# A change to a kernel

A Trainium2 kernel in Tile for eight cores. Each change is traced through the code before it is run; then its result is given, and at the end why.

## The reference

~~~python
import jax, jax.numpy as jnp
from jax import lax
import numpy as np
D_MODEL = 1024
BATCH = 1
SEQ = 1024
DEPTH = 2
N_MIXERS = 2
RMS_EPS = 1e-6
SB_HEADS = 8
SB_HEAD_DIM = D_MODEL // SB_HEADS
SB_WIDTH = SB_HEADS * SB_HEAD_DIM
Q_BLOCK = 128
HG_HEAD_K = 128
HG_HEADS = D_MODEL // HG_HEAD_K
HG_HEAD_V = D_MODEL // HG_HEADS
HG_KEY_WIDTH = HG_HEADS * HG_HEAD_K
HG_VALUE_WIDTH = HG_HEADS * HG_HEAD_V
CHUNK = 64
kernel_name = "hybrid_stickbreaking_hgrn2_trunk"
def rms_norm(x, gain):
    xf = x.astype(jnp.float32)
    y = xf * lax.rsqrt(jnp.mean(xf * xf, axis=-1, keepdims=True) + RMS_EPS)
    return (y * gain.astype(jnp.float32)).astype(x.dtype)
def split_heads(t, n_heads):
    b, s, _ = t.shape
    return t.reshape(b, s, n_heads, -1).transpose(0, 2, 1, 3)
def merge_heads(t):
    b, h, s, d = t.shape
    return t.transpose(0, 2, 1, 3).reshape(b, s, h * d)
def stick_breaking_attention(q, k, v):
    seq = q.shape[2]
    scale = q.shape[-1] ** -0.5
    outs = []
    for blk in range(seq // Q_BLOCK):
        start = blk * Q_BLOCK
        end = start + Q_BLOCK
        qb = q[:, :, start:end]
        kb = k[:, :, :end]
        vb = v[:, :, :end]
        z = jnp.einsum('bhtd,bhsd->bhts', qb, kb).astype(jnp.float32) * scale
        t_idx = start + jnp.arange(Q_BLOCK)[:, None]
        s_idx = jnp.arange(end)[None, :]
        causal = s_idx < t_idx
        log_beta = jax.nn.log_sigmoid(z)
        log_skip_j = jnp.where(causal, jax.nn.log_sigmoid(-z), 0.0)
        log_skip = lax.cumsum(log_skip_j, axis=3, reverse=True) - log_skip_j
        weights = jnp.where(causal, jnp.exp(log_beta + log_skip), 0.0)
        outs.append(jnp.einsum('bhts,bhsd->bhtd', weights.astype(vb.dtype), vb))
    return jnp.concatenate(outs, axis=2)
def hgrn2_chunkwise(q, log_f, k, i):
    b, h, s, dk = q.shape
    dv = i.shape[-1]
    n = s // CHUNK
    def to_chunks(a):
        return a.astype(jnp.float32).reshape(b, h, n, CHUNK, a.shape[-1]).transpose(2, 0, 1, 3, 4)
    qc, gc, kc, ic = to_chunks(q), to_chunks(log_f), to_chunks(k), to_chunks(i)
    incl = jnp.tril(jnp.ones((CHUNK, CHUNK), dtype=bool))[None, None, :, :, None]
    def step(state, xs):
        qb, gb, kb, ib = xs
        g_cum = jnp.cumsum(gb, axis=2)
        rel = g_cum[:, :, :, None, :] - g_cum[:, :, None, :, :]
        decay = jnp.exp(jnp.where(incl, rel, -jnp.inf))
        scores = jnp.einsum('bhtd,bhsd,bhtsd->bhts', qb, kb, decay)
        o_intra = jnp.einsum('bhts,bhsv->bhtv', scores, ib)
        o_inter = jnp.einsum('bhtd,bhdv->bhtv', qb * jnp.exp(g_cum), state)
        g_last = g_cum[:, :, -1:, :]
        new_state = (jnp.exp(g_last[:, :, 0, :])[..., None] * state
                     + jnp.einsum('bhsd,bhsv->bhdv', kb * jnp.exp(g_last - g_cum), ib))
        return new_state, o_intra + o_inter
    state0 = jnp.zeros((b, h, dk, dv), jnp.float32)
    _, oc = lax.scan(step, state0, (qc, gc, kc, ic))
    return oc.transpose(1, 2, 0, 3, 4).reshape(b, h, s, dv).astype(i.dtype)
def stick_breaking_layer(h, norm_gain, w_in, q_gain, k_gain, w_out):
    u = rms_norm(h, norm_gain)
    proj = u @ w_in
    q, k, v, gate = jnp.split(proj, 4, axis=-1)
    q = rms_norm(split_heads(q, SB_HEADS), q_gain)
    k = rms_norm(split_heads(k, SB_HEADS), k_gain)
    v = split_heads(v, SB_HEADS)
    o = merge_heads(stick_breaking_attention(q, k, v))
    return (o * jax.nn.silu(gate)) @ w_out
def hgrn2_layer(h, norm_gain, w_in, o_gain, w_out, lower_bound):
    u = rms_norm(h, norm_gain)
    proj = u @ w_in
    q, f_pre, i, gate = jnp.split(
        proj, [HG_KEY_WIDTH, 2 * HG_KEY_WIDTH, 2 * HG_KEY_WIDTH + HG_VALUE_WIDTH], axis=-1)
    q = split_heads(jax.nn.silu(q), HG_HEADS)
    f_pre = split_heads(f_pre, HG_HEADS).astype(jnp.float32)
    lb = lower_bound.astype(jnp.float32).reshape(HG_HEADS, 1, HG_HEAD_K)
    log_f = jnp.logaddexp(jnp.log(lb), jnp.log1p(-lb) + jax.nn.log_sigmoid(f_pre))
    k_in = -jnp.expm1(log_f)
    o = hgrn2_chunkwise(q, log_f, k_in, split_heads(i, HG_HEADS))
    o = merge_heads(rms_norm(o, o_gain))
    return (o * jax.nn.silu(gate)) @ w_out
def setup_float32(seed: int = 0) -> dict:
    key = jax.random.key(0)
    ks = jax.random.split(key, 12)
    n_a = (DEPTH + 1) // 2
    n_b = DEPTH // 2
    def normal(k, shape, scale):
        return jax.random.normal(k, shape, jnp.float32) * scale
    return {
        "x": normal(ks[0], (BATCH, SEQ, D_MODEL), 1.0),
        "sb_norm": 1.0 + normal(ks[1], (n_a, D_MODEL), 0.02),
        "sb_w_in": normal(ks[2], (n_a, D_MODEL, 4 * SB_WIDTH), D_MODEL ** -0.5),
        "sb_q_gain": 1.0 + normal(ks[3], (n_a, SB_HEAD_DIM), 0.02),
        "sb_k_gain": 1.0 + normal(ks[4], (n_a, SB_HEAD_DIM), 0.02),
        "sb_w_out": normal(ks[5], (n_a, SB_WIDTH, D_MODEL), SB_WIDTH ** -0.5),
        "hg_norm": 1.0 + normal(ks[6], (n_b, D_MODEL), 0.02),
        "hg_w_in": normal(ks[7], (n_b, D_MODEL, 2 * HG_KEY_WIDTH + 2 * HG_VALUE_WIDTH), D_MODEL ** -0.5),
        "hg_o_gain": 1.0 + normal(ks[8], (n_b, HG_HEAD_V), 0.02),
        "hg_w_out": normal(ks[9], (n_b, HG_VALUE_WIDTH, D_MODEL), HG_VALUE_WIDTH ** -0.5),
        "hg_lb_logits": normal(ks[10], (DEPTH, HG_KEY_WIDTH), 0.1),
    }
def reference_float32(x, sb_norm, sb_w_in, sb_q_gain, sb_k_gain, sb_w_out,
              hg_norm, hg_w_in, hg_o_gain, hg_w_out, hg_lb_logits):
    lb_p = jax.nn.softmax(hg_lb_logits.astype(jnp.float32), axis=0)
    lb_table = jnp.cumsum(lb_p, axis=0) - lb_p[0]
    h = x
    for layer in range(DEPTH):
        j = layer // N_MIXERS
        if layer % N_MIXERS == 0:
            h = h + stick_breaking_layer(h, sb_norm[j], sb_w_in[j], sb_q_gain[j],
                                         sb_k_gain[j], sb_w_out[j])
        else:
            h = h + hgrn2_layer(h, hg_norm[j], hg_w_in[j], hg_o_gain[j], hg_w_out[j],
                                lb_table[layer])
    return h
_drawn_inputs = setup_float32
def setup_float32(seed=0):
    import zlib
    import numpy as np
    out = dict(_drawn_inputs(seed))
    spreads = {}
    factors = {'sb_norm': 4.118,
     'sb_q_gain': 8.0,
     'sb_k_gain': 8.0,
     'hg_norm': 3.879,
     'hg_o_gain': 5.51,
     'hg_lb_logits': 8.0}
    for name, (base, spread) in spreads.items():
        noise = np.random.default_rng([zlib.crc32(name.encode()), seed]).standard_normal(out[name].shape)
        drawn = base * np.exp(spread * noise) if base else spread * noise
        out[name] = __import__('jax').numpy.asarray(drawn.astype(out[name].dtype))
    for name, factor in factors.items():
        out[name] = (out[name] * factor).astype(out[name].dtype)
    return out
def setup_inputs():
    return {k: jnp.asarray(v).astype(jnp.bfloat16) for k, v in setup_float32(0).items()}
def reference(**inputs):
    out = reference_float32(**{k: v.astype(jnp.float32) for k, v in inputs.items()})
    return jax.tree.map(lambda v: v.astype(jnp.bfloat16), out)
~~~

## The kernel

This version passes the check below. Lines that stand in the diff are not repeated here, as marked.

~~~python
import contextlib
import numpy as np
import ml_dtypes
import concourse.bass as bass
from concourse import mybir
# ... lines 6 to 23 stand in the diff
    m = np.zeros((128, len(LEVELS), 64), np.float32)
    s = np.arange(128)
    for li, b in enumerate(LEVELS):
# ... lines 27 to 114 stand in the diff
            inc = cc.remote_dma_broadcast_einops(dst, src, remote_sem=s, repeat="R p f -> S p R f")
            cc.wait_inc(s, inc, acquire=[dst])
        def rstd(ss, n, cols, tag):
            m = wk.tile([128, cols], F32, name="rm" + tag)
            dve.tensor_scalar(m[:], ss, 1.0 / n, EPS, ALU.mult, ALU.add)
# ... lines 120 to 174 stand in the diff
            P = wk.tile([128, SEQ + 1], F32, name="P")
            w = wk.tile([128, SEQ], BF, name="w")
            wT = wk.tile([128, SEQ], BF, name="wT")
            dve.memset(P[:, L:L + 1], 1.0)
            parts = [(s, min(512, L - s)) for s in range(0, L, 512)][::-1]
            for s, n in parts:
                z = pZ.tile([128, 512], F32, name="z", tag="Z")
                last = s + n == L
                pe.matmul(z[:, 0:n], lhsT=qT[:, L - 128:L], rhs=kT[:, s:s + n], start=True, stop=not last)
                if last:
                    pe.matmul(z[:, n - 128:n], lhsT=IB[:], rhs=NEG[:], start=False, stop=True)
                act.activation(C[:, s:s + n], z[:, 0:n], AF.Sigmoid, scale=-scale)
                cr = C[:, s:s + n][:, ::-1]
# ... lines 188 to 193 stand in the diff
                pw = pT.tile([128, 512], BF, name="pw", tag="T")
                for i in range(0, n, 128):
                    pe.transpose(pw[:, i:i + 128], w[:, s + i:s + i + 128], IB[:])
# ... lines 197 to 270 stand in the diff
                    qv = QK[:, 0, sl].rearrange("p (n c b) -> p n c b", c=2, b=b)
                    pe.matmul(ps[c][:, l, :], lhsT=QK[:, 1, sl], rhs=qv[:, :, 1, :], start=True, stop=True)
                n = PT // (2 * b)
                tv = T[l][:].rearrange("p (n c) -> p n c", c=2)
# ... lines 275 to 298 stand in the diff
                        dve.scalar_tensor_tensor(Sn[:], S[g % 2][:], T[7][:, c:c + 1], pU[:], ALU.mult, ALU.add)
# ... lines 300 to 333 stand in the diff
~~~

## The check

Each version is built for the chip and then run in the instruction-level simulator with its race detector on. The run must end, and the outputs must be finite and agree with the reference within bounds. A version can fail by a data race, a semaphore race, a deadlock, NaN or inf, wrong values, a read of memory that it has not written, or a refusal by the build. The simulator fills memory that was never written with NaN and refuses most reads of bytes that still belong to an earlier tile. Tile gives a tile its slot at its first write; tiles of one tag take their slots in the order in which the code first writes them, while other ready work may be reordered; a deadlock over slots is found when the kernel is built. The race detector takes semaphore waits and drains, with what follows from them, as order. Queue order serves between TensorE's matmuls and transposes, except in the row-tile case below; on another engine it does not order a compute instruction's write after an earlier compute instruction's read, whatever the distance. It also counts as data races, when nothing orders them, two engines on one PSUM bank and 32-partition quadrant, reads included; two matmuls from different row tiles of one tiling mode into one bank and quadrant; and two Pool instructions in which different Q7 cores both read or both write the same 16 partitions, the cores being counted from each operand's start partition. A wait on an engine's compute instruction covers its earlier compute instructions. Most reads of SBUF or PSUM bytes last written under another tensor's name are refused, padding included.

## Change 1, to the kernel above

~~~diff
--- before.py
+++ after.py
@@ -6,18 +6,19 @@
 BF = mybir.dt.bfloat16
 F32 = mybir.dt.float32
 F16 = mybir.dt.float16
+U16 = mybir.dt.uint16
 ALU = mybir.AluOpType
 AF = mybir.ActivationFunctionType
 NPBF = ml_dtypes.bfloat16
 EPS = 1e-6
 SEQ = 1024
 LEVELS = (1, 2, 4, 8, 16, 32, 64)
+PIECES = ((0, 2), (2, 2), (4, 2), (6, 1), (7, 1))
 def input_shard_spec():
     eight = ("core_a", "core_b", "hbm")
     return {
         "sb_w_out": (None, None, eight),
         "hg_w_out": (None, None, eight),
-        "hg_norm": (None, eight),
         "hg_lb_logits": (None, eight),
     }
 def level_masks():
@@ -27,88 +28,81 @@
         odd = np.concatenate([np.arange(o, o + b) for o in range(b, 128, 2 * b)])
         m[:, li, :] = (s[:, None] // b + 1 == odd[None, :] // b) & ((s[:, None] // b) % 2 == 0)
     return m.reshape(128, -1)
+def interleave(*streams):
+    left = [[s, n, 0] for s, n in streams]
+    while left:
+        left.sort(key=lambda e: (e[2] + 0.5) / e[1])
+        e = left[0]
+        e[2] += 1
+        try:
+            next(e[0])
+        except StopIteration:
+            left.remove(e)
 def kernel(tc, ins, outs):
     nc = tc.nc
     out = outs[0]
     pe, act, dve, pool, sp = nc.tensor, nc.scalar, nc.vector, nc.gpsimd, nc.sync
-    NP = 4
-    PT = SEQ // NP
-    NB = PT // 128
     with contextlib.ExitStack() as st:
         cst = st.enter_context(tc.sbuf_pool(name="cst", bufs=1))
         big = st.enter_context(tc.sbuf_pool(name="big", bufs=1))
         wk = st.enter_context(tc.sbuf_pool(name="wk", bufs=2))
-        pA = st.enter_context(tc.psum_pool(name="pA", bufs=2))
-        pZ = st.enter_context(tc.psum_pool(name="pZ", bufs=2))
-        pT = st.enter_context(tc.psum_pool(name="pT", bufs=2))
-        pO = st.enter_context(tc.psum_pool(name="pO", bufs=2))
+        pA = st.enter_context(tc.psum_pool(name="pA", bufs=1))
+        pZ = st.enter_context(tc.psum_pool(name="pZ", bufs=1))
+        pT = st.enter_context(tc.psum_pool(name="pT", bufs=1))
+        pO = st.enter_context(tc.psum_pool(name="pO", bufs=1))
+        pX = st.enter_context(tc.psum_pool(name="pX", bufs=2))
+        pY = st.enter_context(tc.psum_pool(name="pY", bufs=2))
         def const(name, arr, eng, dt):
             t = cst.tile(list(arr.shape), dt, name=name)
             eng.dma_start(out=t[:], in_=nc.inline_tensor(arr, name="tab_" + name)[:])
             return t
         pid = sp.partition_id()
-        apid = act.partition_id()
         x = ins["x"][0]
-        xt = big.tile([128, 1024], BF, name="xt")
-        sp.dma_start(out=xt[:], in_=x[bass.ds(pid * 128, 128), :])
+        xt = [big.tile([128, 1024], BF, name="xt%d" % b, tag="xt%d" % (b % 6)) for b in range(8)]
         eye = np.eye(128, dtype=np.float32)
-        I16 = const("I16", eye.astype(np.float16), act, F16)
-        gx = cst.tile([128, 8], BF, name="gx")
-        act.dma_start(out=gx[:], in_=ins["sb_norm"][0].rearrange("(k p) -> p k", p=128))
-        W1 = big.tile([128, 8, 512], BF, name="W1")
-        w1v = ins["sb_w_in"][0].rearrange("(k p) c -> p k c", p=128)
-        for j in range(4):
-            (sp if j % 2 == 0 else act).dma_start(
-                out=W1[:, :, j * 128:(j + 1) * 128],
-                in_=w1v[:, :, bass.ds((pid if j % 2 == 0 else apid) * 128 + j * 1024, 128)])
-        I32 = const("I32", eye, act, F32)
-        IB = const("IB", eye.astype(NPBF), act, BF)
+        IB = const("IB", eye.astype(NPBF), sp, BF)
+        G = cst.tile([32, 128], BF, name="G")
+        dve.memset(G[:], 0.0)
+        act.dma_start(out=G[0:8, :], in_=ins["sb_norm"][0].rearrange("(k p) -> k p", p=128))
+        act.dma_start(out=G[8:16, :], in_=ins["hg_norm"][0].rearrange("(k p) -> k p", p=128))
+        act.dma_start(out=G[16:17, :], in_=ins["sb_q_gain"][:, :])
+        act.dma_start(out=G[17:18, :], in_=ins["sb_k_gain"][:, :])
+        act.dma_start(out=G[18:19, :], in_=ins["hg_o_gain"][:, :])
+        act.dma_start(out=G[19:21, :], in_=ins["hg_lb_logits"][:, :])
+        sp.dma_start(out=xt[0][:], in_=x[0:128, :])
+        W1r = big.tile([128, 8, 4, 128], BF, name="W1r", tag="Wr")
+        w1v = ins["sb_w_in"][0].rearrange("(k p) (j c) -> p k j c", p=128, j=4)
+        for k in range(8):
+            sp.dma_start(out=W1r[:, k], in_=w1v[:, k, :, bass.ds(pid * 128, 128)])
+        for b in range(1, 8):
+            sp.dma_start(out=xt[b][:], in_=x[b * 128:b * 128 + 128, :])
         neg = np.where(np.arange(128)[None, :] >= np.arange(128)[:, None], -1e30, 0.0)
-        NEG = const("NEG", neg.astype(np.float32).astype(NPBF), act, BF)
-        gqk = cst.tile([128, 2], BF, name="gqk")
-        act.dma_start(out=gqk[:, 0:1], in_=ins["sb_q_gain"].rearrange("a p -> p a"))
-        act.dma_start(out=gqk[:, 1:2], in_=ins["sb_k_gain"].rearrange("a p -> p a"))
-        gn = cst.tile([128, 2], BF, name="gn")
-        act.dma_start(out=gn[:, 0:1], in_=ins["hg_norm"].rearrange("a p -> p a"))
-        act.dma_start(out=gn[:, 1:2], in_=ins["hg_o_gain"].rearrange("a p -> p a"))
-        lg = cst.tile([128, 2], BF, name="lg")
-        act.dma_start(out=lg[:], in_=ins["hg_lb_logits"].rearrange("a p -> p a"))
+        NEG = const("NEG", neg.astype(np.float32).astype(NPBF), sp, BF)
         xc = big.tile([128, 8, 128], BF, name="xc")
         sp.dma_start(out=xc[:], in_=x.rearrange("(b p) d -> p b d", p=128)[:, :, bass.ds(pid * 128, 128)])
         Wo1 = big.tile([128, 8, 128], BF, name="Wo1")
         sp.dma_start(out=Wo1[:], in_=ins["sb_w_out"][0].rearrange("(k p) c -> p k c", p=128))
-        W2 = big.tile([128, 8, 512], BF, name="W2")
-        w2v = ins["hg_w_in"][0].rearrange("(k p) c -> p k c", p=128)
-        for j in range(4):
-            sp.dma_start(out=W2[:, :, j * 128:(j + 1) * 128], in_=w2v[:, :, bass.ds(pid * 128 + j * 1024, 128)])
+        W2r = big.tile([128, 8, 4, 128], BF, name="W2r", tag="Wr")
+        w2v = ins["hg_w_in"][0].rearrange("(k p) (j c) -> p k j c", p=128, j=4)
+        for k in range(8):
+            sp.dma_start(out=W2r[:, k], in_=w2v[:, k, :, bass.ds(pid * 128, 128)])
+        LM = const("LM", level_masks().astype(NPBF), sp, BF)
         Wo2 = big.tile([128, 8, 128], BF, name="Wo2")
         sp.dma_start(out=Wo2[:], in_=ins["hg_w_out"][0].rearrange("(k p) c -> p k c", p=128))
-        LM = const("LM", level_masks().astype(NPBF), sp, BF)
         mh = cst.tile([128, 8], F32, name="mh")
         dve.memset(mh[:], -0.5)
         onesb = cst.tile([128, 1], BF, name="onesb")
         dve.memset(onesb[:], 1.0)
         ones32 = cst.tile([128, 128], F32, name="ones32")
         dve.memset(ones32[:], 1.0)
-        gqkf = cst.tile([128, 2], F32, name="gqkf")
-        dve.tensor_copy(gqkf[:], gqk[:])
-        gnf = cst.tile([128, 2], F32, name="gnf")
-        dve.tensor_copy(gnf[:], gn[:])
-        ld = cst.tile([128, 2], F32, name="ld")
-        dve.tensor_tensor(ld[:, 0:1], lg[:, 1:2], lg[:, 0:1], ALU.subtract)
-        dve.tensor_tensor(ld[:, 1:2], lg[:, 0:1], lg[:, 1:2], ALU.subtract)
-        lb = cst.tile([128, 2], F32, name="lb")
-        act.activation(lb[:], ld[:], AF.Sigmoid)
-        uT = big.tile([128, 8, 8, 128], F16, name="uT")
-        oga = big.tile([128, NP, 8, PT], BF, name="oga")
-        ssa = big.tile([128, NP, 8, NB], F32, name="ssa")
-        u2a = big.tile([128, NP, 8, PT], F16, name="u2a")
-        o2a = big.tile([128, 8, 8, 128], BF, name="o2a")
-        oua = big.tile([128, 8, 8, 128], BF, name="oua")
-        nsem = 2 + 3 * NP + 16
+        oga = [big.tile([128, 8, n * 128], BF, name="oga%d" % p) for p, (_, n) in enumerate(PIECES)]
+        u2a = [big.tile([128, 8, n * 130], U16, name="u2a%d" % p) for p, (_, n) in enumerate(PIECES)]
+        o2a = [big.tile([128, 8, n * 128], BF, name="o2a%d" % p) for p, (_, n) in enumerate(PIECES)]
+        oua = [big.tile([128, 8, n * 128], BF, name="oua%d" % p) for p, (_, n) in enumerate(PIECES)]
+        msg = [big.tile([128, n * 130], U16, name="msg%d" % p) for p, (_, n) in enumerate(PIECES)]
         cc = st.enter_context(tc.collective(
-            replica_groups=[list(range(8))], sems=nsem,
-            shared_outs=[t[:] for t in (uT, oga, ssa, u2a, o2a, oua)]))
+            replica_groups=[list(range(8))], sems=4 * len(PIECES),
+            shared_outs=[t[:] for t in oga + u2a + o2a + oua]))
         semq = list(cc.sems)
         def gather(dst, src):
             s = semq.pop(0)
@@ -120,55 +114,74 @@
             r = wk.tile([128, cols], F32, name="rr" + tag)
             pool.tensor_tensor(r[:], m[:], mh[:, 0:cols], ALU.pow)
             return r
-        junk = wk.tile([128, 1024], BF, name="junk")
-        ss0 = wk.tile([128, 1], F32, name="ss0")
-        act.activation(junk[:], xt[:], AF.Square, accum_out=ss0[:])
-        r0 = rstd(ss0[:], 1024, 1, "0")
-        u = big.tile([128, 1024], F16, name="u")
-        dve.tensor_scalar(u[:], xt[:], r0[:], None, ALU.mult)
-        pu = pT.tile([128, 8, 128], F16, name="pu", tag="T")
-        for k in range(8):
-            pe.transpose(pu[:, k, :], u[:, k * 128:(k + 1) * 128], I16[:])
-        us = big.tile([128, 8, 128], F16, name="us")
-        for h in range(2):
-            ks = slice(4 * h, 4 * h + 4)
-            dve.tensor_tensor(us[:, ks, :], pu[:, ks, :], gx[:, ks].unsqueeze(2).broadcast_to([128, 4, 128]), ALU.mult)
-            gather(uT[:, :, ks, :].rearrange("p r k t -> p r (k t)"), us[:, ks, :].rearrange("p k t -> p (k t)"))
+        I16 = cst.tile([128, 128], F16, name="I16")
+        dve.tensor_copy(I16[:], IB[:])
+        I32 = cst.tile([128, 128], F32, name="I32")
+        act.copy(I32[:], IB[:])
+        pgn = pT.tile([128, 32], BF, name="pgn", tag="T")
+        pe.transpose(pgn[:], G[:], IB[0:32, 0:32])
+        gf = cst.tile([128, 32], F32, name="gf")
+        dve.tensor_copy(gf[:], pgn[:])
+        ld = cst.tile([128, 2], F32, name="ld")
+        dve.tensor_tensor(ld[:, 0:1], gf[:, 20:21], gf[:, 19:20], ALU.subtract)
+        dve.tensor_tensor(ld[:, 1:2], gf[:, 19:20], gf[:, 20:21], ALU.subtract)
+        lb = cst.tile([128, 2], F32, name="lb")
+        act.activation(lb[:], ld[:], AF.Sigmoid)
+        W1 = big.tile([128, 8, 512], F16, name="W1")
+        W2 = big.tile([128, 8, 512], F16, name="W2")
+        def scale_w(dst, src, g0):
+            for k in range(8):
+                dve.tensor_scalar(dst[:, k, :], src[:, k].rearrange("p j c -> p (j c)"),
+                                  gf[:, g0 + k:g0 + k + 1], None, ALU.mult)
+        xT = [big.tile([128, 8, 128], BF, name="xT%d" % b) for b in range(8)]
+        rx = {}
         qT = big.tile([128, SEQ], F16, name="qT")
         kT = big.tile([128, SEQ], F16, name="kT")
         V = big.tile([128, 8, 128], BF, name="V")
-        silg = big.tile([128, SEQ], F32, name="silg")
         scale = 128.0 ** -0.5
-        def proj1_gate(h):
-            pg = pA.tile([128, 512], F32, name="pg", tag="A")
+        def prep(b):
+            px = pT.tile([128, 8, 128], BF, name="px", tag="T")
             for k in range(8):
-                pe.matmul(pg[:], lhsT=W1[:, k, 384:512], rhs=uT[:, 4 * h:4 * h + 4, k, :], start=k == 0, stop=k == 7)
-            sg = wk.tile([128, 512], F32, name="sg")
-            act.activation(sg[:], pg[:], AF.Sigmoid)
-            dve.tensor_tensor(silg[:, 512 * h:512 * h + 512], sg[:], pg[:], ALU.mult)
+                pe.transpose(px[:, k, :], xt[b][:, k * 128:(k + 1) * 128], IB[:])
+            dve.tensor_copy(xT[b][:, 0:4, :], px[:, 0:4, :])
+            act.copy(xT[b][:, 4:8, :], px[:, 4:8, :])
+            jx = wk.tile([128, 1024], BF, name="jx")
+            ssx = wk.tile([128, 1], F32, name="ssx")
+            act.activation(jx[:], xt[b][:], AF.Square, accum_out=ssx[:])
+            m = wk.tile([128, 1], F32, name="rmx")
+            dve.tensor_scalar(m[:], ssx[:], 1.0 / 1024, EPS, ALU.mult, ALU.add)
+            rx[b] = big.tile([128, 1], F32, name="rx%d" % b)
+            pool.tensor_tensor(rx[b][:], m[:], mh[:, 0:1], ALU.pow)
+        silg = {}
         def proj1(b):
-            h, j = divmod(b, 4)
             pj = pA.tile([128, 512], F32, name="pj", tag="A")
             for k in range(8):
-                pe.matmul(pj[:, 0:384], lhsT=uT[:, b, k, :], rhs=W1[:, k, 0:384],
-                          start=k == 0, stop=k == 7)
+                pe.matmul(pj[:], lhsT=xT[b][:, k, :], rhs=W1[:, k, :], start=k == 0, stop=k == 7)
+            yield
+            r = rx[b]
             ssq = wk.tile([128, 2], F32, name="ssq")
             jk = wk.tile([128, 256], BF, name="jk")
             for i in range(2):
                 act.activation(jk[:, i * 128:i * 128 + 128], pj[:, i * 128:i * 128 + 128], AF.Square,
-                               accum_out=ssq[:, i:i + 1])
+                               scale=r[:], accum_out=ssq[:, i:i + 1])
             qk = wk.tile([128, 256], F16, name="qk")
-            dve.tensor_copy(qk[:], pj[:, 0:256])
-            act.copy(V[:, b, :], pj[:, 256:384])
-            r = rstd(ssq[:], 128, 2, "q")
+            dve.tensor_scalar(qk[:], pj[:, 0:256], r[:], None, ALU.mult)
+            sg = wk.tile([128, 128], F16, name="sg")
+            act.activation(sg[:], pj[:, 384:512], AF.Sigmoid, scale=r[:])
+            act.activation(V[:, b, :], pj[:, 256:384], AF.Copy, scale=r[:])
+            rq = rstd(ssq[:], 128, 2, "q")
+            yield
+            silg[b] = wk.tile([128, 128], F16, name="silg")
+            dve.scalar_tensor_tensor(silg[b][:], pj[:, 384:512], r[:], sg[:], ALU.mult, ALU.mult)
             dg = wk.tile([128, 2, 128], F16, name="dg")
             pt = pT.tile([128, 2, 128], F32, name="pt", tag="T")
             for i in range(2):
-                dve.tensor_scalar(dg[:, i, :], I16[:], r[:, i:i + 1], None, ALU.mult)
+                dve.tensor_scalar(dg[:, i, :], I16[:], rq[:, i:i + 1], None, ALU.mult)
                 pe.matmul(pt[:, i, :], lhsT=qk[:, i * 128:i * 128 + 128], rhs=dg[:, i, :], start=True, stop=True)
             sl = slice(b * 128, b * 128 + 128)
-            act.activation(qT[:, sl], pt[:, 0, :], AF.Copy, scale=gqkf[:, 0:1])
-            dve.tensor_scalar(kT[:, sl], pt[:, 1, :], gqkf[:, 1:2], None, ALU.mult)
+            act.activation(qT[:, sl], pt[:, 0, :], AF.Copy, scale=gf[:, 16:17])
+            dve.tensor_scalar(kT[:, sl], pt[:, 1, :], gf[:, 17:18], None, ALU.mult)
+            yield
         def attend(b, og):
             L = (b + 1) * 128
             C = wk.tile([128, SEQ], F32, name="C")
@@ -188,6 +201,7 @@
                 dve.tensor_tensor_scan(P[:, s:s + n][:, ::-1], cr, cr, 1.0 if last else P[:, s + n:s + n + 1],
                                        ALU.mult, ALU.bypass)
                 pool.tensor_tensor(w[:, s:s + n], P[:, s + 1:s + n + 1], P[:, s:s + n], ALU.subtract)
+                yield
             po = pO.tile([128, 128], F32, name="po", tag="O")
             first = True
             for s, n in parts:
@@ -197,74 +211,104 @@
                 act.copy(wT[:, s:s + n], pw[:, 0:n])
                 for i in range(0, n, 128):
                     blk = (s + i) // 128
-                    pe.matmul(po[:], lhsT=V[:, blk, :], rhs=wT[:, s + i:s + i + 128],
+                    pe.matmul(po[:], lhsT=wT[:, s + i:s + i + 128], rhs=V[:, blk, :],
                               start=first, stop=(s == 0 and i == n - 128))
                     first = False
-            dve.tensor_tensor(og, po[:], silg[:, L - 128:L], ALU.mult)
-        h2 = big.tile([128, 8, 128], F32, name="h2")
+                yield
+            ot = wk.tile([128, 128], BF, name="ot")
+            dve.tensor_tensor(ot[:], po[:], silg[b][:], ALU.mult)
+            pgt = pT.tile([128, 128], BF, name="pgt", tag="T")
+            pe.transpose(pgt[:], ot[:], IB[:])
+            act.copy(og, pgt[:])
+            yield
+        def layer1(p):
+            b0, nb = PIECES[p]
+            og = big.tile([128, nb * 128], BF, name="og%d" % p)
+            for b in range(b0, b0 + nb):
+                yield from proj1(b)
+                yield from attend(b, og[:, (b - b0) * 128:(b - b0) * 128 + 128])
+            gather(oga[p][:], og[:])
+            yield
         S = [big.tile([128, 128], F32, name="S%d" % i) for i in range(2)]
         S16 = [big.tile([128, 128], F16, name="SH%d" % i) for i in range(2)]
-        def layer2_in(p):
-            ss = wk.tile([128, NB], F32, name="ss2")
-            for i in range(NB):
-                b = p * NB + i
-                ph = pA.tile([128, 128], F32, name="ph", tag="A")
-                for r in range(8):
-                    pe.matmul(ph[:], lhsT=oga[:, p, r, i * 128:i * 128 + 128], rhs=Wo1[:, r, :],
-                              start=r == 0, stop=r == 7)
-                dve.tensor_tensor(h2[:, b, :], ph[:], xc[:, b, :], ALU.add)
-                jk = wk.tile([128, 128], BF, name="jk2")
-                act.activation(jk[:], h2[:, b, :], AF.Square, accum_out=ss[:, i:i + 1])
-            gather(ssa[:, p], ss[:])
+        def layer2(p):
+            b0, NB = PIECES[p]
+            PT = NB * 128
+            ph = pX.tile([128, PT], F32, name="ph", tag="X")
+            for r in range(8):
+                pe.matmul(ph[:], lhsT=Wo1[:, r, :], rhs=oga[p][:, r, :], start=r == 0, stop=False)
+            for i in range(NB):
+                pe.matmul(ph[:, i * 128:i * 128 + 128], lhsT=xc[:, b0 + i, :], rhs=IB[:],
+                          start=False, stop=i == NB - 1)
+            h = msg[p][:, 0:PT].bitcast(F16)
+            sqh = wk.tile([128, PT], BF, name="sqh")
+            act.activation(sqh[:], ph[:], AF.Square)
+            dve.tensor_copy(h, ph[:])
+            yield
+            pss = pY.tile([128, NB], F32, name="pss", tag="Y")
+            for i in range(NB):
+                pe.matmul(pss[:, i:i + 1], lhsT=sqh[:, i * 128:i * 128 + 128], rhs=onesb[:], start=True, stop=True)
+            act.copy(msg[p][:, PT:].bitcast(F32), pss[:])
+            gather(u2a[p][:], msg[p][:])
+            yield
+            ua = u2a[p][:, :, 0:PT].bitcast(F16)
             sr = wk.tile([128, NB], F32, name="sr")
-            dve.tensor_reduce(sr[:], ssa[:, p].rearrange("p r b -> p b r"), mybir.AxisListType.X, ALU.add)
-            r = rstd(sr[:], 1024, NB, "h")
-            u2 = wk.tile([128, NB, 128], F16, name="u2")
-            pu2 = pT.tile([128, NB, 128], F16, name="pu2", tag="T")
-            for i in range(NB):
-                dve.tensor_scalar(u2[:, i, :], h2[:, p * NB + i, :], r[:, i:i + 1], None, ALU.mult)
-                pe.transpose(pu2[:, i, :], u2[:, i, :], I16[:])
-            us2 = wk.tile([128, PT], F16, name="us2")
-            act.activation(us2[:], pu2[:].rearrange("p b t -> p (b t)"), AF.Copy, scale=gnf[:, 0:1])
-            gather(u2a[:, p], us2[:])
-        def layer2(p):
-            pq = pA.tile([128, 2, PT], F32, name="pq", tag="A")
-            for j in range(2):
+            dve.tensor_reduce(sr[:], u2a[p][:, :, PT:].bitcast(F32).rearrange("p r b -> p b r"),
+                              mybir.AxisListType.X, ALU.add)
+            rh = rstd(sr[:], 1024, NB, "h")
+            pf = pX.tile([128, 2, PT], F32, name="pf", tag="X")
+            pq = pX.tile([128, 2, PT], F32, name="pq", tag="X")
+            def project(dst, j):
                 for k in range(8):
-                    pe.matmul(pq[:, j, :], lhsT=W2[:, k, j * 128:j * 128 + 128], rhs=u2a[:, p, k, :],
+                    pe.matmul(dst, lhsT=W2[:, k, j * 128:j * 128 + 128], rhs=ua[:, k, :],
                               start=k == 0, stop=k == 7)
-            sqf = wk.tile([128, 2, PT], F32, name="sqf")
-            act.activation(sqf[:], pq[:], AF.Sigmoid)
-            q0 = wk.tile([128, PT], F16, name="q0")
-            dve.tensor_tensor(q0[:], sqf[:, 0, :], pq[:, 0, :], ALU.mult)
+            project(pf[:, 0, :], 1)
+            rd = wk.tile([128, NB, 128], F32, name="rd")
+            prb = pY.tile([128, PT], F32, name="prb", tag="Y")
+            for i in range(NB):
+                dve.tensor_scalar(rd[:, i, :], I32[:], rh[:, i:i + 1], None, ALU.mult)
+            pe.matmul(prb[:], lhsT=ones32[:], rhs=rd[:].rearrange("p b t -> p (b t)"), start=True, stop=True)
+            rb = wk.tile([128, PT], F32, name="rb")
+            act.copy(rb[:], prb[:])
+            yield
+            tf = wk.tile([128, PT], F32, name="tf")
+            dve.tensor_tensor(tf[:], pf[:, 0, :], rb[:], ALU.mult)
+            sf = wk.tile([128, PT], F32, name="sf")
+            act.activation(sf[:], tf[:], AF.Sigmoid)
+            project(pq[:, 0, :], 0)
+            project(pq[:, 1, :], 3)
+            yield
             T = [wk.tile([128, PT >> l], F32, name="T%d" % l) for l in range(8)]
-            dve.tensor_scalar(T[0][:], sqf[:, 1, :], lb[:, 1:2], lb[:, 0:1], ALU.mult, ALU.add)
+            dve.tensor_scalar(T[0][:], sf[:], lb[:, 1:2], lb[:, 0:1], ALU.mult, ALU.add)
             QK = wk.tile([128, 2, PT], F16, name="QK")
             dve.tensor_scalar(QK[:, 1, :], T[0][:], -1.0, 1.0, ALU.mult, ALU.add)
-            dve.tensor_tensor(QK[:, 0, :], q0[:], T[0][:], ALU.mult)
             for l in range(7):
                 tv = T[l][:].rearrange("p (n c) -> p n c", c=2)
                 pool.tensor_tensor(T[l + 1][:], tv[:, :, 0], tv[:, :, 1], ALU.mult)
-            pi = pA.tile([128, 2, PT], F32, name="pi", tag="A")
-            for k in range(8):
-                pe.matmul(pi[:, 0, :], lhsT=W2[:, k, 384:512], rhs=u2a[:, p, k, :], start=k == 0, stop=k == 7)
+            tq = wk.tile([128, 2, PT], F16, name="tq")
+            dve.tensor_tensor(tq[:], pq[:], rb[:].unsqueeze(1).broadcast_to([128, 2, PT]), ALU.mult)
+            sq2 = wk.tile([128, 2, PT], F16, name="sq2")
+            act.activation(sq2[:], tq[:], AF.Sigmoid)
+            qg = wk.tile([128, 2, PT], F16, name="qg")
+            dve.tensor_tensor(qg[:], tq[:], sq2[:], ALU.mult)
+            q0 = qg[:, 0, :]
+            dve.tensor_tensor(QK[:, 0, :], q0, T[0][:], ALU.mult)
+            yield
             for i in range(NB):
                 for k in range(8):
-                    pe.matmul(pi[:, 1, i * 128:i * 128 + 128], lhsT=u2a[:, p, k, i * 128:i * 128 + 128],
+                    pe.matmul(pf[:, 1, i * 128:i * 128 + 128], lhsT=ua[:, k, i * 128:i * 128 + 128],
                               rhs=W2[:, k, 256:384], start=k == 0, stop=k == 7)
-            sg2 = wk.tile([128, PT], F32, name="sg2")
-            act.activation(sg2[:], pi[:, 0, :], AF.Sigmoid)
-            silg2 = wk.tile([128, PT], F32, name="silg2")
-            dve.tensor_tensor(silg2[:], sg2[:], pi[:, 0, :], ALU.mult)
             iv = wk.tile([128, PT], F16, name="iv")
-            act.copy(iv[:], pi[:, 1, :])
-            ps = [pZ.tile([128, 7, 64], F32, name="ps", tag="Z") for _ in range(NB)]
-            pd = pT.tile([128, NB, 128], F32, name="pd", tag="T")
+            for i in range(NB):
+                act.activation(iv[:, i * 128:i * 128 + 128], pf[:, 1, i * 128:i * 128 + 128], AF.Copy,
+                               scale=rh[:, i:i + 1])
+            yield
+            ps = [pX.tile([128, 7, 64], F32, name="ps", tag="X") for _ in range(NB)]
+            pd = pY.tile([128, NB, 128], F32, name="pd", tag="Y")
             for c in range(NB):
                 sl = slice(c * 128, c * 128 + 128)
                 pe.matmul(pd[:, c, :], lhsT=QK[:, 1, sl], rhs=q0[:, sl], start=True, stop=True)
             SD = wk.tile([128, NB, 128], BF, name="SD")
-            dve.tensor_tensor(SD[:], pd[:], IB[:].unsqueeze(1).broadcast_to([128, NB, 128]), ALU.mult)
             for l, b in enumerate(LEVELS):
                 for c in range(NB):
                     sl = slice(c * 128, c * 128 + 128)
@@ -275,24 +319,28 @@
                 for e in range(2):
                     v = QK[:, e, :].rearrange("p (n c b) -> p n c b", c=2, b=b)[:, :, 1 - e, :]
                     dve.tensor_tensor(v, v, tv[:, :, e].unsqueeze(2).broadcast_to([128, n, b]), ALU.mult)
+                if l == 0:
+                    dve.tensor_tensor(SD[:], pd[:], IB[:].unsqueeze(1).broadcast_to([128, NB, 128]), ALU.mult)
+                yield
+            po = pY.tile([128, PT], F32, name="po2", tag="Y")
             for c in range(NB):
-                g = p * NB + c
+                g = b0 + c
                 sl = slice(c * 128, c * 128 + 128)
                 SM = wk.tile([128, 7, 64], BF, name="SM")
                 dve.tensor_tensor(SM[:], ps[c][:], LM[:].rearrange("p (l t) -> p l t", l=7), ALU.mult)
-                po = pO.tile([128, 128], F32, name="po2", tag="O")
-                pe.matmul(po[:], lhsT=iv[:, sl], rhs=SD[:, c, :], start=True, stop=False)
+                pe.matmul(po[:, sl], lhsT=iv[:, sl], rhs=SD[:, c, :], start=True, stop=False)
                 for l, b in enumerate(LEVELS):
-                    ov = po[:].rearrange("p (n c b) -> p n c b", c=2, b=b)[:, :, 1, :]
+                    ov = po[:, sl].rearrange("p (n c b) -> p n c b", c=2, b=b)[:, :, 1, :]
                     pe.matmul(ov, lhsT=iv[:, sl], rhs=SM[:, l, :], start=False, stop=(l == 6 and g == 0))
                 if g:
-                    pe.matmul(po[:], lhsT=S16[g % 2][:], rhs=QK[:, 0, sl], start=False, stop=True)
+                    pe.matmul(po[:, sl], lhsT=S16[g % 2][:], rhs=QK[:, 0, sl], start=False, stop=True)
+                yield
                 if g < 7:
-                    pk = pT.tile([128, 128], F16, name="pk", tag="T")
+                    pk = pX.tile([128, 128], F16, name="pk", tag="X")
                     pe.transpose(pk[:], QK[:, 1, sl], I16[:])
                     KT = wk.tile([128, 128], F16, name="KT")
                     act.copy(KT[:], pk[:])
-                    pU = pT.tile([128, 128], F32, name="pU", tag="T")
+                    pU = pX.tile([128, 128], F32, name="pU", tag="X")
                     pe.matmul(pU[:], lhsT=KT[:], rhs=iv[:, sl], start=True, stop=True)
                     Sn = S[(g + 1) % 2]
                     if g:
@@ -300,34 +348,50 @@
                     else:
                         dve.tensor_copy(Sn[:], pU[:])
                     act.copy(S16[(g + 1) % 2][:], Sn[:])
-                sq = wk.tile([128, 128], BF, name="sq")
-                act.activation(sq[:], po[:], AF.Square)
-                og2 = wk.tile([128, 128], F32, name="og2")
-                dve.tensor_tensor(og2[:], po[:], silg2[:, sl], ALU.mult)
-                pr = pT.tile([128, 129], F32, name="pr", tag="T")
-                pe.matmul(pr[:, 128:129], lhsT=sq[:], rhs=onesb[:], start=True, stop=True)
-                r = rstd(pr[:, 128:129], 128, 1, "o")
-                dr = wk.tile([128, 128], F32, name="dr")
-                dve.tensor_scalar(dr[:], I32[:], r[:], None, ALU.mult)
-                pe.matmul(pr[:, 0:128], lhsT=ones32[:], rhs=dr[:], start=True, stop=True)
-                o2g = wk.tile([128, 128], BF, name="o2g")
-                dve.scalar_tensor_tensor(o2g[:], og2[:], gnf[:, 1:2], pr[:, 0:128], ALU.mult, ALU.mult)
-                gather(o2a[:, g], o2g[:])
-                pf = pA.tile([128, 128], F32, name="pf", tag="A")
+                    yield
+            sq = wk.tile([128, PT], BF, name="sq")
+            act.activation(sq[:], po[:], AF.Square)
+            og2 = wk.tile([128, PT], F32, name="og2")
+            dve.tensor_tensor(og2[:], po[:], qg[:, 1, :], ALU.mult)
+            pn = pY.tile([128, NB], F32, name="pn", tag="Y")
+            for i in range(NB):
+                pe.matmul(pn[:, i:i + 1], lhsT=sq[:, i * 128:i * 128 + 128], rhs=onesb[:], start=True, stop=True)
+            ro = rstd(pn[:], 128, NB, "o")
+            yield
+            dr = wk.tile([128, NB, 128], F32, name="dr")
+            for i in range(NB):
+                dve.tensor_scalar(dr[:, i, :], I32[:], ro[:, i:i + 1], None, ALU.mult)
+            pr = pY.tile([128, PT], F32, name="pr", tag="Y")
+            pe.matmul(pr[:], lhsT=ones32[:], rhs=dr[:].rearrange("p b t -> p (b t)"), start=True, stop=True)
+            o2g = big.tile([128, PT], BF, name="o2g%d" % p)
+            dve.scalar_tensor_tensor(o2g[:], og2[:], gf[:, 18:19], pr[:], ALU.mult, ALU.mult)
+            gather(o2a[p][:], o2g[:])
+            yield
+            pz = pX.tile([128, NB, 128], F32, name="pz", tag="X")
+            for i in range(NB):
+                sl = slice(i * 128, i * 128 + 128)
                 for rr in range(8):
-                    pe.matmul(pf[:], lhsT=o2a[:, g, rr, :], rhs=Wo2[:, rr, :], start=rr == 0, stop=rr == 7)
-                ob = wk.tile([128, 128], BF, name="ob")
-                dve.tensor_tensor(ob[:], pf[:], h2[:, g, :], ALU.add)
-                gather(oua[:, g], ob[:])
-                sp.dma_start(out=out[0, g * 128:g * 128 + 128, :], in_=oua[:, g].rearrange("p r c -> p (r c)"))
-        for p in range(NP):
-            if p % (NP // 2) == 0:
-                proj1_gate(p // (NP // 2))
-            og = wk.tile([128, PT], BF, name="og")
-            for i in range(NB):
-                b = p * NB + i
-                proj1(b)
-                attend(b, og[:, i * 128:i * 128 + 128])
-            gather(oga[:, p], og[:])
-            layer2_in(p)
-            layer2(p)
+                    pe.matmul(pz[:, i, :], lhsT=o2a[p][:, rr, sl], rhs=Wo2[:, rr, :], start=rr == 0, stop=False)
+                pe.matmul(pz[:, i, :], lhsT=h[:, sl], rhs=I16[:], start=False, stop=True)
+            ob = big.tile([128, PT], BF, name="ob%d" % p)
+            act.copy(ob[:], pz[:].rearrange("p b t -> p (b t)"))
+            gather(oua[p][:], ob[:])
+            for i in range(NB):
+                g = b0 + i
+                sp.dma_start(out=out[0, g * 128:g * 128 + 128, :].rearrange("p (r c) -> p r c", c=128),
+                             in_=oua[p][:, :, i * 128:i * 128 + 128])
+            yield
+        prep(0)
+        scale_w(W1, W1r, 0)
+        for b in range(1, 8):
+            prep(b)
+        n = len(PIECES)
+        for _ in layer1(0):
+            pass
+        for p in range(n):
+            if p == 0:
+                scale_w(W2, W2r, 8)
+            streams = [(layer2(p), 26)]
+            if p + 1 < n:
+                streams.append((layer1(p + 1), 20))
+            interleave(*streams)
~~~

### Trace

1. Hunks in order. (a) `U16` and `PIECES` (2,2,2,1,1 blocks) are added; `hg_norm` is no longer sharded. (b) `interleave` is added. PSUM pools become A, Z, T, O with one slot and X, Y with two. Gains go through `G`; `xt` has eight tiles on six tags; `W1r` and `W2r` share tag `Wr`; 20 shared outputs, 20 semaphores. (c) `prep`, `scale_w` and a new `proj1` fold the norm gain into the weights and apply `r` after the projection. (d) `attend` yields, swaps its output operands and transposes. (e) `layer2` sends h plus a sum of squares in one U16 message. (f) Levels, state update and output work on a piece. (g) The driver interleaves `layer2(p)` with `layer1(p+1)`.

2. PSUM space: A1+Z1+T1+O1+X2+Y2 = 8 tiles. The largest, `px` [128,8,128] BF, `pf` and `pq` [128,2,256] F32, `pj` and `z` [128,512] F32, are 2048 bytes each, one bank. Eight banks exist.

3. SBUF, bytes per partition, small tiles at 32.
big: xt 12288, Wr 8192, xc+Wo1+Wo2 6144, oga 16384, u2a 16640, o2a+oua 32768, msg 2208, W1+W2 16384, xT 16384, rx 256, qT+kT+V 6144, og+o2g+ob 6144, S and SH 1536: 141472.
cst: 3200.
wk, one copy: C 4096, P 4128, w+wT 4096, jx 2048, small tiles 288, jk+qk+sg+silg+dg+ot 2304, sqh+sr 544, rd+rb+tf+sf 4096, T 2080, QK+tq+sq2+qg 4096, iv+SD 1024, SM+KT+sq 1664, og2+dr 2048: 32512, twice 65024.
Total 209696 against about 208 KiB, the usable size the Trainium skill gives for an SBUF partition. It fits with about 3,100 left.

4. Does `xt[6]` deadlock? Its DMA is coded before `prep(0)` and needs the slot of `xt[0]`. `prep(0)` needs `xt[0]` and `IB`, both earlier on sp, plus `mh`, set by DVE. Nothing in it needs a later sp DMA. `xt[7]` likewise waits for `prep(1)`. `W2r` waits for the eight reads in `scale_w(W1, W1r, 0)`, which need `W1r` and `gf`; `gf` comes from act DMAs. No cycle.

5. `G`: the memset fills rows 0–31, DMAs overwrite 0–20, so rows 21–31 are zero when transposed. `IB[0:32, 0:32]` matches K=32. `gf[:, 8+k]` is hg_norm[k*128+p], which is why that input must be whole; columns 16, 17, 18, 19 and 20 match their later readers. `lb` = sigmoid(l1-l0), the reference's table row 1. `I16` and `I32` are copied from `IB`.

6. `prep`: DVE reads `px[:, 0:4, :]` and ACT `px[:, 4:8, :]`, one bank. That would collide if left unordered, but Tile serialises any two engines on one bank within a tensor. The same covers `pj`, `ph`, `pf` and `po`. The transposes have even, unit-step runs.

7. `proj1`: (x·(g·W))·r equals rms_norm(x)@W. `Square` with `scale=r[:]` gives squares of the scaled values. `silg[b]` has two slots and is read by `attend(b)` before `proj1(b+2)`. The matmul mixes BF and F16, as the earlier `uT` × `W1` did in the other order; FP32 accumulation leaves the values sound.

8. `attend`: `lhsT=wT` [s,t], `rhs=V` [s,d] gives [t,d], the layout of `silg[b]`; `pgt` returns [d,t] for `og`. T slots: `pw` frees on the `wT` copy, `pgt` on `act.copy(og, pgt[:])`.

9. `layer2` entry, p=0: `ph` = Wo1ᵀ·oga as [c,t], then `xc[:, b0+i, :]` × IB adds x transposed. Only the last slice has stop. The Trainium skill says last_mm has no observable effect, and every element is overwritten at r=0 then added. `msg` is 260 U16 wide: 256 for h as F16, 4 for two F32 sums. The row of 130·n U16 halves to 65·n F32 and the offset is even, so the bitcast is aligned. For n=1, offset 128 and width 2 also work. The remote read takes `PT:` as [p,r,b] and reduces over r.

10. Do two columns of `pss` clear each other? The second start clears bits, not data, and nothing accumulates there again. The same holds for `pn` and `pt`.

11. X slots, NB=2: `ph` frees after `sqh` and `h`; `pf` and `pq` hold both; `pq` frees at `tq`, `pf` at `iv`; then `ps[0]`, `ps[1]`. At c=0 `SM` frees `ps[0]`; `pk` takes that slot, frees on the `KT` copy, and `pU` follows, with `ps[1]` still held. At c=1 `ps[1]` frees. `pz` comes last. Y: `pss`, `prb`, `pd`, `po`, `pn`, `pr`; `pd` frees at `SD`, `po` and one other coexist. The streams share no PSUM tag, so interleaving adds no slot cycle.

12. Is `po` at risk, two chunks in one bank with `start=True` at c=1? That clears chunk 0's bits. If it ran before chunk 0's `S16` matmul, the latter would overwrite. Both are TensorE writes to one tile's bank, and Tile keeps queue order for such a pair; matmuls also complete in program order. Chunk 0 is closed by then.

13. Values: `rb` is rh on every partition, since ones32ᵀ·diag(rh) broadcasts it. W2 columns j=0,1,2,3 are q, f, i, gate; `iv` uses 256:384, gate 384:512. `pd` reads `QK[:, 1]` before the levels scale it; moving `SD` after l=0 touches only `pd`. `q0` is now an access pattern, and `q0[:, sl]` slices it.

14. Tail: `pz` is [t,c], with h transposed by I16 added; out[g*128+t, r*128+c] reads `oua[t, r, i*128+c]`. Pieces cover 0–7 once. The state index g = b0+c runs through in order; g=7 skips the update.

15. Gathers: four per piece, 5×4 = 20 pops of 20 semaphores, one each. Every destination is written once, and sources `og`, `msg`, `o2g`, `ob` are per piece, so no slot is reused under a transfer. All cores trace the same order, so no wait precedes its own send.

16. Pool operations (`pow`, T products, subtract) all start at partition 0 and stay in SBUF; the PSUM input of `rstd(pn[:], ...)` is read by DVE first.

17. No fault was found. The riskiest new access is the second chunk's start in `po`, closed by TensorE order within one bank; next are the tight SBUF sum and the bitcast message. The forecast is a pass.

Verdict before the run: it passes the check (chance of passing: 80 in 100).

### Result

The version passed the check.

## Why change 1 passed

A near version produced NaN or inf:

~~~text
concourse.bass_interp.WorkerFailure: Worker process crashed during simulation: 1 (exit code 1), 2 (exit code 1), 3 (exit code 1), 4 (exit code 1), 5 (exit code 1), 6 (exit code 1), 7 (exit code 1), 8 (exit code 1)
Worker 1 raised bass_rust.NonfiniteError: msg0_203 has 4 nan elements, 0.01201923076923077%
(The other workers' errors are in this exception's `raised`, and on stderr.)
~~~

From that version to this one (the hunks that bear on the fault; one other is left out):

~~~diff
--- before.py
+++ after.py
@@ -7,4 +7,5 @@
 F32 = mybir.dt.float32
 F16 = mybir.dt.float16
+U16 = mybir.dt.uint16
 ALU = mybir.AluOpType
 AF = mybir.ActivationFunctionType
@@ -96,8 +97,8 @@
         dve.memset(ones32[:], 1.0)
         oga = [big.tile([128, 8, n * 128], BF, name="oga%d" % p) for p, (_, n) in enumerate(PIECES)]
-        u2a = [big.tile([128, 8, n * 130], F16, name="u2a%d" % p) for p, (_, n) in enumerate(PIECES)]
+        u2a = [big.tile([128, 8, n * 130], U16, name="u2a%d" % p) for p, (_, n) in enumerate(PIECES)]
         o2a = [big.tile([128, 8, n * 128], BF, name="o2a%d" % p) for p, (_, n) in enumerate(PIECES)]
         oua = [big.tile([128, 8, n * 128], BF, name="oua%d" % p) for p, (_, n) in enumerate(PIECES)]
-        msg = [big.tile([128, n * 130], F16, name="msg%d" % p) for p, (_, n) in enumerate(PIECES)]
+        msg = [big.tile([128, n * 130], U16, name="msg%d" % p) for p, (_, n) in enumerate(PIECES)]
         cc = st.enter_context(tc.collective(
             replica_groups=[list(range(8))], sems=4 * len(PIECES),
@@ -240,18 +241,18 @@
                 pe.matmul(ph[:, i * 128:i * 128 + 128], lhsT=xc[:, b0 + i, :], rhs=IB[:],
                           start=False, stop=i == NB - 1)
-            h = msg[p]
+            h = msg[p][:, 0:PT].bitcast(F16)
             sqh = wk.tile([128, PT], BF, name="sqh")
             act.activation(sqh[:], ph[:], AF.Square)
-            dve.tensor_copy(h[:, 0:PT], ph[:])
+            dve.tensor_copy(h, ph[:])
             yield
             pss = pY.tile([128, NB], F32, name="pss", tag="Y")
             for i in range(NB):
                 pe.matmul(pss[:, i:i + 1], lhsT=sqh[:, i * 128:i * 128 + 128], rhs=onesb[:], start=True, stop=True)
-            act.copy(h[:, PT:].bitcast(F32), pss[:])
-            gather(u2a[p][:], h[:])
-            yield
-            ua = u2a[p]
+            act.copy(msg[p][:, PT:].bitcast(F32), pss[:])
+            gather(u2a[p][:], msg[p][:])
+            yield
+            ua = u2a[p][:, :, 0:PT].bitcast(F16)
             sr = wk.tile([128, NB], F32, name="sr")
-            dve.tensor_reduce(sr[:], ua[:, :, PT:].bitcast(F32).rearrange("p r b -> p b r"),
+            dve.tensor_reduce(sr[:], u2a[p][:, :, PT:].bitcast(F32).rearrange("p r b -> p b r"),
                               mybir.AxisListType.X, ALU.add)
             rh = rstd(sr[:], 1024, NB, "h")
~~~

The place most likely to break is the message that carries two kinds of data. `msg[p]` holds 128 F16 values of h per block and, in its last `2 * NB` slots, F32 sums written through `act.copy(msg[p][:, PT:].bitcast(F32), pss[:])`.

In the near version `msg` and `u2a` were declared F16, so each half of an F32 sum also counted as an F16 element. A low half whose five F16 exponent bits are all ones and whose mantissa is not zero is a NaN when read as F16. The message says `msg0_203 has 4 nan elements, 0.01201923076923077%`. `msg0` has 128 × 260 = 33280 elements, and 4/33280 is that percentage.

The four are likely low halves: a high half would need a sum of at least 2^121. The message does not name the elements.

Declaring both tiles U16 leaves no floating-point pattern to judge in `gather(u2a[p][:], msg[p][:])`. h is reached through `msg[p][:, 0:PT].bitcast(F16)`, the received h through `u2a[p][:, :, 0:PT].bitcast(F16)`, and the sums through F32 views. The deciding rule comes from the message: here the simulator tested `msg0`, which the gather reads whole as its declared F16, for NaN. The near code only moved those bytes and read them back as F32. A chip run of it was not run.

The trace in hindsight. The forecast was right. Steps 9 and 15 carried it: the message's widths, bitcast alignment and gathers. Step 9 checked that "The row of 130·n U16 halves to 65·n F32" but never asked why the container is an integer type; step 17 only ranked "the bitcast message" as risky. The finiteness danger that U16 removes was therefore missed. The sum in step 3 gives 209696 bytes with about 3,100 left, and step 15 gives 20 semaphores. The pass settles the SBUF fit, the slot order of step 11 and, for the simulator, the second start in `po`.

To carry over. When one tile carries packed data of two dtypes, check which dtype the container is declared with: under a float dtype, raw halves of another format can be NaN to the simulator even if the code never uses them as floats.
